# A change to a kernel

A Trainium2 kernel in Tile. Each change is traced through the code before it is run; then its result is given, and at the end why.

## The inputs

From the reference program:

~~~python
D_MODEL = 1024
BATCH = 1
SEQ = 256
DEPTH = 2
CHUNK = 64
Q_BLOCK = 128
PLE_DIM = 256
MIX_WIDTH = D_MODEL // 2
POOL_WINDOWS = (2, 4, 8, 16)
POOL_GROUPS = len(POOL_WINDOWS)
POOL_GROUP_DIM = MIX_WIDTH // POOL_GROUPS
CONV_WIDTH = 3
ATTN_HEADS = 4
ATTN_HEAD_DIM = MIX_WIDTH // (2 * ATTN_HEADS)
ATTN_V_DIM = 2 * ATTN_HEAD_DIM
ATTN_QK_WIDTH = ATTN_HEADS * 2 * ATTN_HEAD_DIM
ATTN_V_WIDTH = ATTN_HEADS * ATTN_V_DIM
N_BRANCHES = 3
D_IN = 4 * MIX_WIDTH + 2 * ATTN_QK_WIDTH + ATTN_V_WIDTH + N_BRANCHES * D_MODEL
D_FF = 4 * D_MODEL
EPS = 1e-6
NEG_INF = -1e30
kernel_name = 'hybrid_pool_conv_diffattn_block'
_drawn_inputs = setup_inputs
def setup_inputs(seed: int = 0) -> dict:
    key = jax.random.key(seed)
    ks = jax.random.split(key, 24)
    nrm = lambda k, shape, s: jax.random.normal(k, shape, jnp.float32) * s
    gain = lambda k, shape: 1.0 + 0.1 * jax.random.normal(k, shape, jnp.float32)
    L = DEPTH
    return {
        'x': nrm(ks[0], (BATCH, SEQ, D_MODEL), 1.0),
        'p': nrm(ks[1], (DEPTH, BATCH, SEQ, PLE_DIM), 1.0),
        'norm_mix_g': gain(ks[2], (L, D_MODEL)),
        'w_in': nrm(ks[3], (L, D_MODEL, D_IN), D_MODEL ** -0.5),
        'pool_w': nrm(ks[4], (L, POOL_GROUPS, POOL_GROUP_DIM, POOL_GROUP_DIM), POOL_GROUP_DIM ** -0.5),
        'pool_scale': gain(ks[5], (L, MIX_WIDTH)),
        'conv_w': nrm(ks[6], (L, CONV_WIDTH, MIX_WIDTH), CONV_WIDTH ** -0.5),
        'q_norm_g': gain(ks[7], (L, ATTN_HEAD_DIM)),
        'k_norm_g': gain(ks[8], (L, ATTN_HEAD_DIM)),
        'lam_q1': nrm(ks[9], (L, ATTN_HEAD_DIM), 0.1),
        'lam_k1': nrm(ks[10], (L, ATTN_HEAD_DIM), 0.1),
        'lam_q2': nrm(ks[11], (L, ATTN_HEAD_DIM), 0.1),
        'lam_k2': nrm(ks[12], (L, ATTN_HEAD_DIM), 0.1),
        'sub_norm_g': gain(ks[13], (L, ATTN_V_DIM)),
        'w_pool_out': nrm(ks[14], (L, MIX_WIDTH, D_MODEL), MIX_WIDTH ** -0.5),
        'w_conv_out': nrm(ks[15], (L, MIX_WIDTH, D_MODEL), MIX_WIDTH ** -0.5),
        'w_attn_out': nrm(ks[16], (L, ATTN_V_WIDTH, D_MODEL), ATTN_V_WIDTH ** -0.5),
        'w_o': nrm(ks[17], (L, D_MODEL, D_MODEL), D_MODEL ** -0.5),
        'norm_mlp_g': gain(ks[18], (L, D_MODEL)),
        'w_up': nrm(ks[19], (L, D_MODEL, D_FF), D_MODEL ** -0.5),
        'w_down': nrm(ks[20], (L, D_FF, D_MODEL), D_FF ** -0.5),
        'norm_ple_g': gain(ks[21], (L, D_MODEL)),
        'w_ple_gate': nrm(ks[22], (L, D_MODEL, D_MODEL), D_MODEL ** -0.5),
        'w_ple_proj': nrm(ks[23], (L, PLE_DIM, D_MODEL), PLE_DIM ** -0.5),
    }
def setup_inputs(seed=0):
    import zlib
    import numpy as np
    out = dict(_drawn_inputs(seed))
    spreads = {}
    factors = {'lam_q1': 6.337, 'lam_q2': 4.043, 'norm_ple_g': 3.686}
    for name, (base, spread) in spreads.items():
        noise = np.random.default_rng([zlib.crc32(name.encode()), seed]).standard_normal(out[name].shape)
        drawn = base * np.exp(spread * noise) if base else spread * noise
        out[name] = __import__('jax').numpy.asarray(drawn.astype(out[name].dtype))
    for name, factor in factors.items():
        out[name] = (out[name] * factor).astype(out[name].dtype)
    return out
~~~

## The kernel

This version passes the check below. Parts that the changes do not touch are left out, as marked.

~~~python
import math
from contextlib import ExitStack
import concourse.bass as bass
import concourse.tile as tile
from concourse import mybir
from concourse._compat import with_exitstack
F32 = mybir.dt.float32
F32R = mybir.dt.float32r
AF = mybir.ActivationFunctionType
ALU = mybir.AluOpType
AX = mybir.AxisListType
P = 128
S = 256
NT = S // P
D = 1024
KD = D // P
DEPTH = 2
MIX = 512
FF = 4096
PLE = 256
NH = 4
HD = 64
EPS = 1e-6
NEG = -1e30
WINDOWS = (2, 4, 8, 16)
PAD = 16
UNIT = 1024
WARM = 10
UNIT_COLS = {"A": 512, "B": 256, "C": 128, "P": 512}
A_IN, C_X, C_B, C_C, Q, K, V, GATE = (MIX * i for i in range(8))
PC_GMIX, PC_GMLP, PC_GPLE = 0, 8, 16
PC_PSCALE = 24
PC_CONV = 28
PC_QG, PC_KG, PC_SG = 40, 41, 42
PC_N = 44
CC_ID = 0
CC_INV = P
CC_N = P + 4 * PAD
def weight_plan():
    plan = []
    for i in range(DEPTH):
        def a(name, ks, c):
            plan.extend(("A", name, i, k, c) for k in ks)
        def b(name, ks, cs):
            plan.extend(("B", name, i, k, c) for c in cs for k in ks)
        full, half, low, high = (0, 2, 4, 6), (0, 2), (0, 2), (4, 6)
        for ks in (low, high):
            a("w_in", ks, Q)
            a("w_in", ks, K)
        b("w_in", (0, 4), (A_IN, A_IN + 256))
        a("w_in", full, V)
        plan.append(("P", "", i, 0, 0))
        for c in (C_X, C_C, C_B):
            b("w_in", (0, 4), (c, c + 256))
        for f in range(2):
            a("w_in", full, GATE + f * 512)
        for f in range(2):
            a("w_pool_out", half, f * 512)
        for br, nm in ((1, "w_conv_out"), (2, "w_attn_out")):
            for f in range(2):
                a("w_in", full, GATE + br * D + f * 512)
                a(nm, half, f * 512)
        for ks in (low, high):
            for f in range(2):
                a("w_o", ks, f * 512)
        a("w_ple_proj", (0,), 0)
        for k in (0, 4):
            b("w_up", (k,), (0, 256))
        for j in range(1, 9):
            if j < 8:
                plan.extend(("C", "w_up", i, 0, c) for c in range(j * 512, (j + 1) * 512, P))
            for f in range(2):
                a("w_down", (4 * j - 4, 4 * j - 2), f * 512)
        a("w_ple_proj", (0,), 512)
        for f in range(2):
            a("w_ple_gate", full, f * 512)
    return plan
class WeightStream:
    STAGE_BUFS = 3
    AHEAD = 4
    def __init__(self, ctx, tc, w):
        self.nc = tc.nc
        self.w = w
        self.plan = weight_plan()
        self.stage_pool = ctx.enter_context(tc.tile_pool(name="wstage", bufs=self.STAGE_BUFS))
        self.part_pool = ctx.enter_context(tc.tile_pool(name="wpart", bufs=self.AHEAD + 1))
        self.keep_pool = ctx.enter_context(tc.tile_pool(name="wkeep", bufs=1))
        self.stage = {}
        self.parts = {}
        self.next_dma = 0
        self.next_split = 0
        self.pos = 0
    def load(self, parts=1, between=None):
        if self.next_dma < len(self.plan):
            t = self.stage_pool.tile([P, 2 * UNIT], F32, tag="stage", name="stage")
            src = self.w[self.next_dma // 2]
            n = 2 * UNIT // parts
            for c in range(0, 2 * UNIT, n):
                self.nc.sync.dma_start(out=t[:, c:c + n], in_=src[:, c:c + n])
                if between is not None and c == n:
                    between()
            for u in range(2):
                self.stage[self.next_dma + u] = t[:, u * UNIT:(u + 1) * UNIT]
            self.next_dma += 2
    def prefetch(self, upto, between=None):
        while self.next_split < min(len(self.plan), upto):
            u = self.next_split
            src = self.stage.pop(u)
            pool, tag = (self.keep_pool, "keep") if self.plan[u][0] == "P" else (self.part_pool, "w")
            hi = pool.tile([P, UNIT], F32R, tag=f"{tag}hi", name="whi")
            lo = pool.tile([P, UNIT], F32R, tag=f"{tag}lo", name="wlo")
            self.parts[u] = (hi, lo)
            step = UNIT // 2 if u < 2 else UNIT
            for c in range(0, UNIT, step):
                cs = slice(c, c + step)
                self.nc.scalar.copy(out=hi[:, cs], in_=src[:, cs])
                self.nc.vector.tensor_sub(out=lo[:, cs], in0=src[:, cs], in1=hi[:, cs].bitcast(F32))
                if between is not None and c == 0:
                    between()
            self.next_split += 1
            if u % 2 == 1:
                self.load()
    def take(self, kind, name, layer, k, c):
        assert self.plan[self.pos] == (kind, name, layer, k, c), (self.plan[self.pos], (kind, name, layer, k, c))
        self.prefetch(self.pos + 1 + self.AHEAD)
        hi, lo = self.parts.pop(self.pos)
        self.pos += 1
        n = UNIT_COLS[kind]
        return hi.rearrange("p (k n) -> p k n", n=n), lo.rearrange("p (k n) -> p k n", n=n)
@with_exitstack
def kernel_body(
    ctx: ExitStack,
    tc: tile.TileContext,
    x: bass.AP,
    xT: bass.AP,
# ... lines 136 to 140 left out
):
    nc = tc.nc
    const = ctx.enter_context(tc.tile_pool(name="const", bufs=1))
    ws = WeightStream(ctx, tc, w)
    u8 = ctx.enter_context(tc.tile_pool(name="u8", bufs=4))
    u4 = ctx.enter_context(tc.tile_pool(name="u4", bufs=10))
    u2 = ctx.enter_context(tc.tile_pool(name="u2", bufs=16))
    sm = ctx.enter_context(tc.tile_pool(name="sm", bufs=4))
    ps_acc = ctx.enter_context(tc.tile_pool(name="ps_acc", bufs=4, space=bass.MemoryType.PSUM))
    ps_bp = ctx.enter_context(tc.tile_pool(name="ps_bp", bufs=4, space=bass.MemoryType.PSUM))
    def acc_tile():
        return ps_acc.tile([P, 512], F32, tag="acc", name="acc")
    def acc_pair():
        return [acc_tile() for _ in range(NT)]
    def bp_tile():
        return ps_bp.tile([P, 2, S], F32, tag="bp", name="bp")
    def tr_tile():
        return ps_bp.tile([P, 512], F32, tag="bp", name="tr")
    def t8(dt=F32):
        return u8.tile([P, KD, S], dt, tag="t8", name="t8")
    def t4(dt=F32):
        return u4.tile([P, 4 * (S + PAD)], dt, tag="t4", name="t4")
    def t4v(dt=F32):
        return t4(dt)[:, 0:4 * S].rearrange("p (g t) -> p g t", t=S)
    def t2(dt=F32):
        return u2.tile([P, 512], dt, tag="t2", name="t2")
    def small(n, name):
        return sm.tile([P, n], F32, tag=name, name=name)
    h = [[const.tile([P, 512], F32, tag=f"h{t}{f}", name=f"h{t}{f}") for f in range(2)] for t in range(NT)]
    csb = const.tile([P, CC_N], F32, tag="csb", name="csb")
    par = const.tile([P, DEPTH, PC_N], F32, tag="par", name="par")
    lam_sb = const.tile([P, DEPTH, 4 * HD], F32, tag="lam_sb", name="lam_sb")
    xT_sb = t8()
    ones = const.tile([P, P], F32, tag="ones", name="ones")
    nc.gpsimd.memset(ones, 1.0)
    idle = tr_tile()
    for _ in range(WARM):
        nc.tensor.matmul(idle[:, 0:P], lhsT=ones, rhs=ones, start=True, stop=True)
    nc.scalar.dma_start(out=par, in_=params)
    warm = const.tile([P, 1], F32, tag="warm", name="warm")
    nc.scalar.copy(out=warm, in_=ones[:, 0:1])
    def load_xT(k0, k1):
        nc.sync.dma_start(out=xT_sb[:, k0:k1, :], in_=xT[:, k0:k1, :])
    load_xT(0, 1)
    ws.load(4, lambda: load_xT(1, 4))
    ws.load(2)
    load_xT(4, 8)
    ws.load()
    def load_x(f):
        for t in range(NT):
            nc.sync.dma_start(out=h[t][f], in_=x[0, t * P:(t + 1) * P, f * 512:(f + 1) * 512])
    ident = csb[:, CC_ID:CC_ID + P]
    invcnt = csb[:, CC_INV:CC_INV + 4 * PAD].rearrange("p (g t) -> p g t", t=PAD)
    mhalf = const.tile([P, 16], F32, tag="mhalf", name="mhalf")
    nc.gpsimd.memset(mhalf, -0.5)
    qT = [const.tile([P, NH, S], F32R, tag=f"qT{j}", name=f"qT{j}") for j in range(2)]
    lam = const.tile([P, DEPTH], F32, tag="lam", name="lam")
    sgs = const.tile([P, DEPTH], F32, tag="sgs", name="sgs")
    lam_init = [0.8 - 0.6 * math.exp(-0.3 * i) for i in range(DEPTH)]
    def prepare_lam(i):
        lv = lam_sb[:, i, :].rearrange("p (a b d) -> p a b d", a=2, b=2)
        pr = sm.tile([P, 2, HD], F32, tag="lampr", name="lampr", bufs=1)
        nc.vector.tensor_mul(out=pr, in0=lv[:, :, 0, :], in1=lv[:, :, 1, :])
        ls = small(2, "lams")
        nc.vector.tensor_reduce(out=ls, in_=pr, axis=AX.X, op=ALU.add)
        le = small(2, "lame")
        nc.scalar.activation(out=le, in_=ls, func=AF.Exp)
        nc.vector.tensor_sub(out=lam[:, i:i + 1], in0=le[:, 0:1], in1=le[:, 1:2])
        nc.vector.tensor_scalar_add(out=lam[:, i:i + 1], in0=lam[:, i:i + 1], scalar1=lam_init[i])
        nc.vector.tensor_scalar_mul(out=sgs[:, i:i + 1], in0=par[:, i, PC_SG:PC_SG + 1],
                                    scalar1=1.0 - lam_init[i])
    def unit_a(accs, xh, xl, name, i, k, c, kx, first, last):
        wh, wl = ws.take("A", name, i, k, c)
        order = [(t, j) for j in range(2) for t in range(NT)] if first else [(t, j) for t in range(NT) for j in range(2)]
        for t, j in order:
            tk = slice(t * P, (t + 1) * P)
            nc.tensor.matmul(accs[t], lhsT=xh[:, kx + j, tk], rhs=wh[:, j, :], start=first and j == 0, stop=False)
            nc.tensor.matmul(accs[t], lhsT=xh[:, kx + j, tk], rhs=wl[:, j, :], start=False, stop=False)
            nc.tensor.matmul(accs[t], lhsT=xl[:, kx + j, tk], rhs=wh[:, j, :], start=False, stop=last and j == 1)
    def unit_b(bp, xh, xl, name, i, k, c, kx=None):
        wh, wl = ws.take("B", name, i, k, c)
        kx = k if kx is None else kx
        for m in range(2):
            ms = slice(m * P, (m + 1) * P)
            for j in range(4):
                first = k + j == 0 and m == 0
                last = k + j == KD - 1
                nc.tensor.matmul(bp[:, m, :], lhsT=wh[:, j, ms], rhs=xh[:, kx + j, :],
                                 start=first, stop=False, skip_group_check=True)
                nc.tensor.matmul(bp[:, m, :], lhsT=wh[:, j, ms], rhs=xl[:, kx + j, :],
                                 start=False, stop=False, skip_group_check=True)
                nc.tensor.matmul(bp[:, m, :], lhsT=wl[:, j, ms], rhs=xh[:, kx + j, :],
                                 start=False, stop=last, skip_group_check=True)
    def unit_c(bank, xs, name, i, c):
        wh, wl = ws.take("C", name, i, 0, c)
        xk = [xs[k // 4][:, 2 * (k % 4):2 * (k % 4) + 2, :] for k in range(KD)]
        for k0 in range(0, KD, 4):
            for k in range(k0, k0 + 4):
                nc.tensor.matmul(bank, lhsT=wh[:, k, :], rhs=xk[k], start=k == 0, stop=False, skip_group_check=True)
            for k in range(k0, k0 + 4):
                nc.tensor.matmul(bank[:, 1, :], lhsT=wl[:, k, :], rhs=xk[k][:, 0, :], start=False, stop=k == KD - 1,
                                 skip_group_check=True)
    def stats_half(ss, f):
        for t in range(NT):
            sq = t2()
            nc.scalar.activation(out=sq, in_=h[t][f], func=AF.Square, scale=1.0 / math.sqrt(D),
                                 accum_out=ss[:, 2 * f + t:2 * f + t + 1])
    def gain_split(hi, lo, src, g):
        nc.scalar.activation(out=hi, in_=src, func=AF.Copy, scale=g)
        nc.vector.scalar_tensor_tensor(out=lo, in0=src, scalar=g, in1=hi.bitcast(F32),
                                       op0=ALU.mult, op1=ALU.subtract)
    def transpose_half(xh, xl, src, f, gain, k0=0):
        for kk in range(0, 4, 2):
            tr = tr_tile()
            for j in range(2):
                for t in range(NT):
                    nc.tensor.transpose(tr[:, j * S + t * P:j * S + (t + 1) * P],
                                        src[t][f][:, (kk + j) * P:(kk + j + 1) * P], ident)
# ... lines 259 to 262 left out
            for j in range(2):
                gain_split(xh[:, k + j - k0, :], xl[:, k + j - k0, :], tr[:, j * S:(j + 1) * S], gain[:, k + j:k + j + 1])
    def mean_eps(ss):
        me = small(2, "me")
        nc.vector.tensor_add(out=me, in0=ss[:, 0:2], in1=ss[:, 2:4])
        nc.vector.tensor_scalar_add(out=me, in0=me, scalar1=EPS)
        return me
    def rsqrt(me, n, name):
        r = small(n, name)
        nc.gpsimd.tensor_tensor(out=r, in0=me, in1=mhalf[:, 0:n], op=ALU.pow)
        return r
    def split(hi, lo, src):
        nc.scalar.copy(out=hi, in_=src)
        nc.vector.tensor_sub(out=lo, in0=src, in1=hi.bitcast(F32))
    uh, ul = t8(F32R), t8(F32R)
    def first_split(*ks):
        for k in ks:
            gain_split(uh[:, k, :], ul[:, k, :], xT_sb[:, k, :], par[:, 0, PC_GMIX + k:PC_GMIX + k + 1])
# ... lines 281 to 287 left out
    ss = small(4, "ss")
    for i in range(DEPTH):
        units = []
        side = {}
        def at(u, fn, *args):
            side.setdefault(u, []).append((fn, args))
        def add(fn, *args):
            units.append((fn, args))
            return len(units) - 1
        def add_a(accs, xs, name, ks, c, k0=0, kn=KD):
            for k in ks:
                u = add(lambda k=k: unit_a(get(accs), *xs(), name, i, k, c, k - k0, k == k0, k == k0 + kn - 2))
            return u
        tiles = {}
        def get(key):
            if key not in tiles:
                tiles[key] = (bp_tile() if key[0] == "bp" else
                              [bp_tile().rearrange("p m t -> p (m t)") for _ in range(NT)] if key[0] == "bpair" else
                              acc_pair())
            return tiles[key]
        st = {"u": (uh, ul), "ss": ss}
        last_layer = i == DEPTH - 1
        def mix_stats():
            me = mean_eps(st["ss"])
            st["rstd"] = rsqrt(me, 2, "rstd")
            rs2 = small(2, "rstdsq")
            nc.vector.reciprocal(out=rs2, in_=me)
            st["rstdsq"] = rs2
# ... lines 316 to 331 left out
        def bcast_rstd():
            rb_ps = tr_tile()
            for t in range(NT):
                dg = sm.tile([P, P], F32, tag="diag", name="diag", bufs=2)
# ... lines 336 to 343 left out
        def qk_stats(nm, t):
            sq = t2()
            nc.scalar.activation(out=sq, in_=tiles[(nm,)][t], func=AF.Square, scale=1.0 / math.sqrt(HD))
            ms = small(8, "qms")
            nc.vector.tensor_reduce(out=ms, in_=sq.rearrange("p (g d) -> p g d", d=HD), axis=AX.X, op=ALU.add)
            nc.vector.tensor_scalar(out=ms, in0=ms, scalar1=st["rstdsq"][:, t:t + 1], scalar2=EPS,
                                    op0=ALU.mult, op1=ALU.add)
            qkr[nm, t] = rsqrt(ms, 8, "qrs")
        def qk_scale(nm, t):
            r = qkr[nm, t]
            nc.vector.tensor_scalar_mul(out=r, in0=r, scalar1=st["rstd"][:, t:t + 1])
            qs = t2()
            nc.vector.tensor_mul(out=qs.rearrange("p (g d) -> p g d", d=HD),
                                 in0=tiles[(nm,)][t].rearrange("p (g d) -> p g d", d=HD),
                                 in1=r.unsqueeze(2).broadcast_to([P, 8, HD]))
            qkr[nm, t] = qs
        def head_transpose(src):
            tr = tr_tile()
            for hd in range(NH):
                nc.tensor.transpose(tr[:, hd * P:(hd + 1) * P], src[:, hd * P:(hd + 1) * P], ident)
            return tr.rearrange("p (h t) -> p h t", t=P)
        def key_tiles():
            st["kp"] = [t8(F32R).rearrange("p (h a) t -> p h a t", a=2) for _ in range(2)]
            for kp in st["kp"]:
                for a in range(2):
                    nc.gpsimd.memset(kp[(1 - a) * HD:(2 - a) * HD, :, a, :].bitcast(F32), 0.0)
        def qk_transpose(nm, t):
            tk = slice(t * P, (t + 1) * P)
            tr = head_transpose(qkr.pop((nm, t)))
            if nm == "q":
                gain_split(qT[0][:, :, tk], qT[1][:, :, tk], tr, par[:, i, PC_QG:PC_QG + 1])
                return
            for a in range(2):
                rows = slice(a * HD, (a + 1) * HD)
                gain_split(*[kp[rows, :, a, tk] for kp in st["kp"]], tr[rows], par[rows, i, PC_KG:PC_KG + 1])
# ... lines 379 to 392 left out
        def add_b(nm, c0, evac):
            for m in range(2):
                for k in (0, 4):
                    u = add(lambda m=m, k=k: unit_b(get(("bp", nm, m)), *xu(), "w_in", i, k, c0 + 256 * m))
                at(u, lambda m=m: evac(m, tiles.pop(("bp", nm, m))))
            return u
        W = S + PAD
        def padded(pad):
            v = t4().rearrange("p (g t) -> p g t", t=W)
            nc.gpsimd.memset(v[:, :, PAD - pad:PAD], 0.0)
            return v
        def evac_a(m, bp):
            if m == 0:
                st["ap"] = padded(PAD)
            nc.vector.tensor_mul(out=st["ap"][:, 2 * m:2 * m + 2, PAD:], in0=bp, in1=st["rbc"])
# ... lines 408 to 410 left out
        def evac_v():
            for t, a in enumerate(tiles.pop(("v",))):
                vt = t2()
                nc.scalar.activation(out=vt, in_=a, func=AF.Copy, scale=st["rstd"][:, t:t + 1])
                vs.append(vt)
        at(u_v, evac_v)
        def take_kept():
            parts = ws.take("P", "", i, 0, 0)
            st["pw"] = [v[:, 0, :].rearrange("p (g c) -> p g c", c=P) for v in parts]
            st["p"] = [v[:, 1, :].rearrange("p (k t) -> p k t", t=S) for v in parts]
# ... lines 421 to 461 left out
        def probs_start(key, t, heads):
            pend[key] = (t, heads, *probs(t, heads))
        def probs_end(key):
            combine(*pend.pop(key))
# ... lines 466 to 482 left out
        def att_values(t):
            nb = t + 1
            oa[t] = acc_tile()
            for hd in range(NH):
                for b in range(nb):
                    jb = hd * nb + b
                    nc.tensor.matmul(oa[t][:, hd * P:(hd + 1) * P], lhsT=aT[t][:, jb * P:(jb + 1) * P],
                                     rhs=vs[b][:, hd * P:(hd + 1) * P], start=b == 0, stop=b == nb - 1)
# ... lines 491 to 499 left out
        def att_scale(t):
            r = yt[t]
            nc.vector.tensor_mul(out=r, in0=r, in1=z1[t])
            y = t2()
            nc.vector.tensor_mul(out=y.rearrange("p (g d) -> p g d", d=P),
                                 in0=oa.pop(t).rearrange("p (g d) -> p g d", d=P),
                                 in1=r.unsqueeze(2).broadcast_to([P, NH, P]))
            yt[t] = y
        def att_out(t):
            if "yc" not in st:
                st["yc"] = (t4v(F32R), t4v(F32R))
            tk = slice(t * P, (t + 1) * P)
            gain_split(st["yc"][0][:, :, tk], st["yc"][1][:, :, tk], head_transpose(yt.pop(t)), sgs[:, i:i + 1])
# ... lines 513 to 522 left out
        at(u_att + 7, att_out, 1)
        def evac_x(m, bp):
            if m == 0:
                st["z"] = padded(2)
            nc.vector.tensor_mul(out=st["z"][:, 2 * m:2 * m + 2, PAD:], in0=bp, in1=st["rbc2"])
        def evac_c(m, bp):
            zs = st["z"][:, 2 * m:2 * m + 2, PAD:]
            nc.vector.tensor_mul(out=zs, in0=bp, in1=zs)
        def evac_b(m, bp):
            if m == 0:
                st["b"] = t4v()
            nc.vector.tensor_mul(out=st["b"][:, 2 * m:2 * m + 2, :], in0=bp, in1=st["rbc"])
        add_b("x", C_X, evac_x)
        add_b("c", C_C, evac_c)
        u_b = add_b("b", C_B, evac_b)
        def window(step):
            if step == 0:
                st["sa"] = t4().rearrange("p (g t) -> p g t", t=W)
                st["sb"] = t4().rearrange("p (g t) -> p g t", t=W)
            src, dst = [(st["ap"], st["sa"]), (st["sa"], st["sb"]), (st["sb"], st["sa"]), (st["sa"], st["sb"])][step]
            n = 1 << step
            nc.vector.tensor_add(out=dst[:, step:, 2 * n - 1:W], in0=src[:, step:, 2 * n - 1:W],
                                 in1=src[:, step:, n - 1:W - n])
# ... lines 546 to 589 left out
        def conv_gate(m):
            if m == 0:
                st["yb"] = (t4v(F32R), t4v(F32R))
            ms = slice(2 * m, 2 * m + 2)
            nc.vector.tensor_mul(out=st["cv"][:, ms, :], in0=st["b"][:, ms, :], in1=st["cv"][:, ms, :])
            split(st["yb"][0][:, ms, :], st["yb"][1][:, ms, :], st["cv"][:, ms, :])
# ... lines 596 to 601 left out
        def gate(br, f):
            for t, a in enumerate(tiles.pop(("g", br, f))):
                sig[br, t, f] = t2()
                nc.scalar.activation(out=sig[br, t, f], in_=a, func=AF.Sigmoid, scale=st["rstd"][:, t:t + 1])
        def merge(br, f):
            for t, a in enumerate(tiles.pop(("p", br, f))):
                sg = sig.pop((br, t, f))
                nc.vector.tensor_mul(out=sg, in0=a, in1=sg)
                if br == 0:
                    mg[t][f] = sg
                else:
                    nc.vector.tensor_add(out=mg[t][f], in0=mg[t][f], in1=sg)
        def merge_t(f):
            if f == 0:
                st["m"] = (t8(F32R), t8(F32R))
            transpose_half(*st["m"], mg, f, None)
        def add_gate(br, f):
            at(add_a(("g", br, f), xu, "w_in", (0, 2, 4, 6), GATE + br * D + f * 512), gate, br, f)
        def add_proj(br, f, nm, key):
            u = add_a(("p", br, f), lambda: st[key], nm, (0, 2), f * 512, 0, 4)
            at(u, merge, br, f)
            return u
        for f in range(2):
            add_gate(0, f)
# ... lines 626 to 633 left out
        def residual(f):
            for t, a in enumerate(tiles.pop(("o", f))):
                nc.vector.tensor_add(out=h[t][f], in0=a, in1=h[t][f])
        def mlp_norm(f):
            if f == 0:
                st["x"] = []
                st["ss"] = small(4, "ss")
            st["x"].append(t8(F32R))
            parts = [st["x"][f].rearrange("p (k a) t -> p k a t", a=2)[:, :, a, :] for a in range(2)]
            transpose_half(*parts, h, f, par[:, i, PC_GMLP:PC_GMLP + KD], 4 * f)
        for ks in ((0, 2), (4, 6)):
            for f in range(2):
                u = add_a(("o", f), lambda: st["m"], "w_o", ks, f * 512)
                if ks[0]:
                    at(u, residual, f)
                    at(u + 1, mlp_norm, f)
                    at(u + 3, lambda f=f: stats_half(st["ss"], f))
        def mlp_stats():
            st["r2"] = small(2, "r2")
            nc.vector.reciprocal(out=st["r2"], in_=mean_eps(st["ss"]))
        at(u + 5, mlp_stats)
        pj = {}
        def evac_p(key, f):
            for t, a in enumerate(tiles.pop(key)):
                pj[t, f] = t2()
                nc.scalar.copy(out=pj[t, f], in_=a)
        u = add_a(("pj", 0), lambda: st["p"], "w_ple_proj", (0,), 0, 0, 2)
        at(u, evac_p, ("pj", 0), 0)
        def relu_sq(m):
            if m == 0:
                st["s", 0] = (t4v(F32R), t4v(F32R))
            sh, sl = st["s", 0]
            ms = slice(2 * m, 2 * m + 2)
            r = t2().rearrange("p (m t) -> p m t", t=S)
            nc.vector.tensor_scalar_max(out=r, in0=tiles.pop(("bp", "up", 0, m)), scalar1=0.0)
            s2 = t2().rearrange("p (m t) -> p m t", t=S)
            nc.scalar.activation(out=sh[:, ms, :], in_=r, func=AF.Square)
            nc.scalar.activation(out=s2, in_=r, func=AF.Square)
            nc.vector.tensor_sub(out=sl[:, ms, :], in0=s2, in1=sh[:, ms, :].bitcast(F32))
        def relu_sq_c(j, m):
            if m == 0:
                st["s", j] = (t4v(F32R), t4v(F32R))
            sh, sl = st["s", j]
            bank = tiles.pop(("bp", "up", j, m))
            z, s2 = t2()[:, 0:S], t2()[:, 0:S]
            nc.scalar.copy(out=z, in_=bank[:, 1, :])
            nc.vector.tensor_add(out=z, in0=bank[:, 0, :], in1=z)
            nc.vector.scalar_tensor_tensor(out=s2, in0=z, scalar=0.0, in1=z, op0=ALU.max, op1=ALU.mult)
            split(sh[:, m, :], sl[:, m, :], s2)
        def first_up(m, k):
            xs = st["x"][k // 4].rearrange("p (k a) t -> p k a t", a=2)
            unit_b(get(("bp", "up", 0, m)), xs[:, :, 0, :], xs[:, :, 1, :], "w_up", i, k, 256 * m, 0)
        def add_down(j, f):
            for k in (0, 2):
                u = add(lambda k=k: unit_a(get(("d", f)), *st["s", j], "w_down", i, 4 * j + k, f * 512, k,
                                           j == 0 and k == 0, j == 7 and k == 2))
            return u
        def mlp_residual(f):
            for t, a in enumerate(tiles.pop(("d", f))):
                nc.vector.scalar_tensor_tensor(out=h[t][f], in0=a, scalar=st["r2"][:, t:t + 1], in1=h[t][f],
                                               op0=ALU.mult, op1=ALU.add)
        def ple_norm(f):
            if f == 0:
                st["e"] = (t8(F32R), t8(F32R))
                st["ss"] = small(4, "ss")
            transpose_half(*st["e"], h, f, par[:, i, PC_GPLE:PC_GPLE + KD])
        for k in (0, 4):
            for m in range(2):
                u = add(first_up, m, k)
                if k:
                    at(u, relu_sq, m)
        for j in range(1, 9):
            if j < 8:
                for m in range(4):
                    u = add(lambda j=j, m=m: unit_c(get(("bp", "up", j, m)), st["x"], "w_up", i, j * 512 + P * m))
                    at(u, relu_sq_c, j, m)
            for f in range(2):
                u = add_down(j - 1, f)
                if j == 8:
                    at(u, mlp_residual, f)
                    at(u + 1, ple_norm, f)
                    at(u + 3, lambda f=f: stats_half(st["ss"], f))
        def ple_stats():
            st["rstd"] = rsqrt(mean_eps(st["ss"]), 2, "rstd")
        at(u + 4, ple_stats)
        u = add_a(("bpair", "pj", 1), lambda: st["p"], "w_ple_proj", (0,), 512, 0, 2)
        at(u, evac_p, ("bpair", "pj", 1), 1)
        def ple_cols(t, f, a, c, n):
            cs = slice(c, c + n)
            sg = t2()[:, 0:n]
            nc.scalar.activation(out=sg, in_=a, func=AF.Sigmoid, scale=st["rstd"][:, t:t + 1])
            nc.vector.tensor_mul(out=sg, in0=sg, in1=pj[t, f][:, cs])
            nc.vector.tensor_add(out=h[t][f][:, cs], in0=h[t][f][:, cs], in1=sg)
            if last_layer:
                nc.sync.dma_start(out=out[0, t * P:(t + 1) * P, f * 512 + c:f * 512 + c + n], in_=h[t][f][:, cs])
        def ple_out(f):
            for t, a in enumerate(tiles.pop(("e", f))):
                ple_cols(t, f, a, 0, 512)
        def next_norm(f):
            if f == 0:
                st["nu"] = (t8(F32R), t8(F32R))
                st["ss"] = small(4, "ss")
            transpose_half(*st["nu"], h, f, par[:, i + 1, PC_GMIX:PC_GMIX + KD])
            stats_half(st["ss"], f)
        tail = []
        def tail_units(ks):
            if not tail:
                tail.extend((t, c, n, acc_tile()) for t, c, n in ((0, 0, 512), (1, 0, 256), (1, 256, 256)))
            parts = [(k, *ws.take("A", "w_ple_gate", i, k, 512)) for k in ks]
            eh, el = st["e"]
            for t, c, n, a in tail:
                tk, cs = slice(t * P, (t + 1) * P), slice(c, c + n)
                for k, wh, wl in parts:
                    for j in range(2):
                        for lhs, rhs in ((eh, wh), (eh, wl), (el, wh)):
                            nc.tensor.matmul(a[:, 0:n], lhsT=lhs[:, k + j, tk], rhs=rhs[:, j, cs],
                                             start=k + j == 0 and lhs is eh and rhs is wh,
                                             stop=k + j == KD - 1 and lhs is el)
                if ks[-1] == KD - 2:
                    for o in range(0, n, 256):
                        ple_cols(t, 1, a[:, o:o + 256], c + o, 256)
        for f in range(2):
            if last_layer and f == 1:
                for ks in ((0,), (2,), (4, 6)):
                    add(tail_units, ks)
                break
            u = add_a(("e", f), lambda: st["e"], "w_ple_gate", (0, 2, 4, 6), f * 512)
            at(u, ple_out, f)
            if not last_layer:
                at(u + 1, next_norm, f)
        for u in range(len(units) + 8):
            if u < len(units):
                fn, args = units[u]
                fn(*args)
            for fn, args in side.pop(u, []):
                fn(*args)
        if not last_layer:
            uh, ul = st["nu"]
            ss = st["ss"]
def _pack(inp):
    import numpy as np
    units = []
    for kind, name, i, k, c in weight_plan():
        if kind == "P":
            units.append(np.concatenate([inp["pool_w"][i].transpose(1, 0, 2).reshape(P, 4 * P),
                                         inp["p"][i, 0].T.reshape(2, P, S).transpose(1, 0, 2).reshape(P, 2 * S)],
                                        axis=1))
            continue
        wt = inp[name][i]
        nc_ = UNIT_COLS[kind]
        nk = UNIT // nc_
        blk = wt[k * P:(k + nk) * P, c:c + nc_].reshape(nk, P, nc_).transpose(1, 0, 2)
        units.append(blk.reshape(P, UNIT))
    w = np.stack(units).reshape(-1, 2, P, UNIT).transpose(0, 2, 1, 3).reshape(-1, P, 2 * UNIT)
    def cols(v):
        return v.reshape(-1, P).T
    pars = []
    for i in range(DEPTH):
        qk2 = [np.tile(inp[nm][i], 2)[:, None] for nm in ("q_norm_g", "k_norm_g")]
        pars.append(np.concatenate(
            [cols(inp[nm][i]) for nm in ("norm_mix_g", "norm_mlp_g", "norm_ple_g", "pool_scale")]
            + [cols(inp["conv_w"][i][j]) for j in range(3)]
            + qk2
            + [cols(inp["sub_norm_g"][i]), np.zeros((P, 1), np.float32)], axis=1))
    params = np.stack(pars, axis=1)
    lamv = np.stack([inp[nm] for nm in ("lam_q1", "lam_k1", "lam_q2", "lam_k2")], axis=1).reshape(1, DEPTH, 4 * HD)
    lamv = np.tile(lamv, (P, 1, 1))
    inv = np.stack([1.0 / np.minimum(np.arange(PAD) + 1, win) for win in WINDOWS]).astype(np.float32)
    consts = np.concatenate([np.eye(P, dtype=np.float32), np.tile(inv.reshape(1, -1), (P, 1))], axis=1)
    xT = inp["x"][0].T.reshape(KD, P, S).transpose(1, 0, 2)
    return {"x": inp["x"], "xT": xT, "w": w, "params": params, "lamv": lamv, "consts": consts}
def kernel(**inputs):
    import numpy as _np
    import concourse.bacc as _bacc
    import concourse.tile as _tile
    from concourse import mybir as _mybir
    from concourse.bass_utils import run_bass_kernel_spmd as _run
    nc = _bacc.Bacc("TRN2", target_bir_lowering=False, num_devices=1)
    packed = _pack({n: _np.asarray(a) for n, a in inputs.items()})
    arrays, args = {}, []
    for name, a in packed.items():
        a = _np.ascontiguousarray(a)
        arrays[f"in_{name}_dram"] = a
        args.append(nc.dram_tensor(f"in_{name}_dram", a.shape, _mybir.dt.from_np(a.dtype), kind="ExternalInput").ap())
    args.append(nc.dram_tensor("out_0_dram", (1, S, D), F32, kind="ExternalOutput").ap())
    with _tile.TileContext(nc, schedule_with_timeline_sim=True) as tc:
        kernel_body(tc, *args)
    r = _run(nc, [arrays], core_ids=[0])
    return r.results[0]["out_0_dram"]
~~~

## The check

Each version is built for the chip and then run in the instruction-level simulator with its race detector on. The run must end, and the outputs must be finite and agree with the reference within bounds. A version can fail by a data race, a semaphore race, a deadlock, NaN or inf, wrong values, a read of memory that it has not written, or a refusal by the build. The simulator fills memory that was never written with NaN and refuses most reads of bytes that still belong to an earlier tile. Tile gives a tile its slot at its first write; tiles of one tag take their slots in the order in which the code first writes them, while other ready work may be reordered; a deadlock over slots is found when the kernel is built.

## Change 1, to the kernel above

~~~diff
--- before.py
+++ after.py
@@ -26,7 +26,19 @@
 PAD = 16
 UNIT = 1024
 WARM = 10
-UNIT_COLS = {"A": 512, "B": 256, "C": 128, "P": 512}
+UNIT_COLS = {"A": 512, "B": 256, "C": 128, "P": 512, "S": 512}
+GROUPS = (0, 4)
+def mlp_order():
+    order = []
+    for j in range(0, 8, 4):
+        order += [("up", b, m) for b in (j, j + 1) for m in range(4)]
+        ups = [[("up", b, m), ("up", b, m + 1)] for b in (j + 2, j + 3) for m in (0, 2)]
+        downs = [[("down", b, f)] for b in (j + 2, j + 3) for f in range(2)]
+        prods = [("S", j, n) for n in (1, 5, 3, 6, 7, 2, 4)]
+        for n, step in enumerate(ups + downs):
+            order += step
+            order += prods[n:n + 1]
+    return order
 A_IN, C_X, C_B, C_C, Q, K, V, GATE = (MIX * i for i in range(8))
 PC_GMIX, PC_GMLP, PC_GPLE = 0, 8, 16
 PC_PSCALE = 24
@@ -66,15 +78,43 @@
         a("w_ple_proj", (0,), 0)
         for k in (0, 4):
             b("w_up", (k,), (0, 256))
-        for j in range(1, 9):
-            if j < 8:
-                plan.extend(("C", "w_up", i, 0, c) for c in range(j * 512, (j + 1) * 512, P))
-            for f in range(2):
-                a("w_down", (4 * j - 4, 4 * j - 2), f * 512)
+        for what, j, n in mlp_order():
+            if what == "up" and j:
+                plan.append(("C", "w_up", i, 0, j * 512 + n * P))
+            elif what == "down":
+                a("w_down", (4 * j, 4 * j + 2), n * 512)
+            elif what == "S":
+                plan.extend(("S", n, i, k, j) for k in (0, 2))
         a("w_ple_proj", (0,), 512)
         for f in range(2):
             a("w_ple_gate", full, f * 512)
     return plan
+def quarter(i, j, h, f):
+    return tuple(("A", "w_down", i, 4 * (j + h) + k, 512 * f) for k in (0, 2))
+def transfer_plan():
+    out = []
+    plan = weight_plan()
+    u = 0
+    while u < len(plan):
+        if plan[u][0] != "S":
+            n = 2 if u + 1 < len(plan) and plan[u + 1][0] != "S" else 1
+            out.append((tuple(range(u, u + n)), tuple(plan[u:u + n])))
+        else:
+            n = 2
+            _, prod, i, _, j = plan[u]
+            at = {1: (0, 0), 3: (1, 1), 2: (1, 0)}.get(prod)
+            out.append(((u, u + 1), at and quarter(i, j, *at)))
+        u += n
+    return out
+def weight_blocks():
+    place = {}
+    for _, block in transfer_plan():
+        if block:
+            place.setdefault(block, len(place))
+    for i in range(DEPTH):
+        for j in GROUPS:
+            place.setdefault(quarter(i, j, 0, 1), len(place))
+    return place
 class WeightStream:
     STAGE_BUFS = 3
     AHEAD = 4
@@ -82,26 +122,60 @@
         self.nc = tc.nc
         self.w = w
         self.plan = weight_plan()
+        self.transfers = transfer_plan()
+        self.place = weight_blocks()
+        self.last_unit = {units[-1]: n for n, (units, _) in enumerate(self.transfers)}
         self.stage_pool = ctx.enter_context(tc.tile_pool(name="wstage", bufs=self.STAGE_BUFS))
         self.part_pool = ctx.enter_context(tc.tile_pool(name="wpart", bufs=self.AHEAD + 1))
         self.keep_pool = ctx.enter_context(tc.tile_pool(name="wkeep", bufs=1))
+        self.new_sums = None
+        self.sums = {}
         self.stage = {}
         self.parts = {}
         self.next_dma = 0
         self.next_split = 0
         self.pos = 0
     def load(self, parts=1, between=None):
-        if self.next_dma < len(self.plan):
-            t = self.stage_pool.tile([P, 2 * UNIT], F32, tag="stage", name="stage")
-            src = self.w[self.next_dma // 2]
-            n = 2 * UNIT // parts
-            for c in range(0, 2 * UNIT, n):
+        while self.next_dma < len(self.transfers):
+            units, block = self.transfers[self.next_dma]
+            self.next_dma += 1
+            kind, prod, i, _, j = self.plan[units[0]]
+            size = len(units) * UNIT
+            if kind == "S" and prod == 1:
+                if i not in self.sums:
+                    self.sums[i] = self.new_sums()
+                t, second = self.sums[i]
+            elif block:
+                t = self.stage_pool.tile([P, 2 * UNIT], F32, tag="stage", name="stage")
+            else:
+                t = self.sums[i][prod == 7]
+            for n, u in enumerate(units):
+                self.stage[u] = t[:, n * UNIT:(n + 1) * UNIT]
+            if not block:
+                continue
+            src = self.w[self.place[block]]
+            n = size // parts
+            for c in range(0, size, n):
                 self.nc.sync.dma_start(out=t[:, c:c + n], in_=src[:, c:c + n])
                 if between is not None and c == n:
                     between()
-            for u in range(2):
-                self.stage[self.next_dma + u] = t[:, u * UNIT:(u + 1) * UNIT]
-            self.next_dma += 2
+            if kind == "S" and prod == 1:
+                self.nc.sync.dma_start(out=second, in_=self.w[self.place[quarter(i, j, 0, 1)]])
+            return
+    def add_to(self, t, i, j, h, f):
+        self.nc.gpsimd.dma_start(out=t, in_=self.w[self.place[quarter(i, j, h, f)]], accum_op=ALU.add)
+    def sums_after(self, u):
+        kind, prod, i, k, j = self.plan[u]
+        if kind != "S" or k != 2:
+            return
+        fst, snd = self.sums[i]
+        if prod == 1:
+            self.nc.vector.tensor_add(out=fst, in0=fst, in1=snd)
+            self.add_to(snd, i, j, 1, 1)
+        elif prod == 5:
+            self.add_to(fst, i, j, 1, 1)
+        elif prod == 6:
+            self.add_to(fst, i, j, 1, 0)
     def prefetch(self, upto, between=None):
         while self.next_split < min(len(self.plan), upto):
             u = self.next_split
@@ -118,7 +192,8 @@
                 if between is not None and c == 0:
                     between()
             self.next_split += 1
-            if u % 2 == 1:
+            self.sums_after(u)
+            if u in self.last_unit and self.transfers[self.last_unit[u]][1]:
                 self.load()
     def take(self, kind, name, layer, k, c):
         assert self.plan[self.pos] == (kind, name, layer, k, c), (self.plan[self.pos], (kind, name, layer, k, c))
@@ -164,6 +239,7 @@
         return t4(dt)[:, 0:4 * S].rearrange("p (g t) -> p g t", t=S)
     def t2(dt=F32):
         return u2.tile([P, 512], dt, tag="t2", name="t2")
+    ws.new_sums = lambda: [t8().rearrange("p k t -> p (k t)") for _ in range(2)]
     def small(n, name):
         return sm.tile([P, n], F32, tag=name, name=name)
     h = [[const.tile([P, 512], F32, tag=f"h{t}{f}", name=f"h{t}{f}") for f in range(2)] for t in range(NT)]
@@ -211,12 +287,24 @@
                                     scalar1=1.0 - lam_init[i])
     def unit_a(accs, xh, xl, name, i, k, c, kx, first, last):
         wh, wl = ws.take("A", name, i, k, c)
-        order = [(t, j) for j in range(2) for t in range(NT)] if first else [(t, j) for t in range(NT) for j in range(2)]
+        begins = first if isinstance(first, tuple) else (first,) * NT
+        order = [(t, j) for j in range(2) for t in range(NT)] if begins[0] else [(t, j) for t in range(NT) for j in range(2)]
         for t, j in order:
             tk = slice(t * P, (t + 1) * P)
-            nc.tensor.matmul(accs[t], lhsT=xh[:, kx + j, tk], rhs=wh[:, j, :], start=first and j == 0, stop=False)
-            nc.tensor.matmul(accs[t], lhsT=xh[:, kx + j, tk], rhs=wl[:, j, :], start=False, stop=False)
-            nc.tensor.matmul(accs[t], lhsT=xl[:, kx + j, tk], rhs=wh[:, j, :], start=False, stop=last and j == 1)
+            for n, (lhs, rhs) in enumerate(((xh, wh), (xh, wl), (xl, wh))):
+                nc.tensor.matmul(accs[t], lhsT=lhs[:, kx + j, tk], rhs=rhs[:, j, :],
+                                 start=begins[t] and j == 0 and n == 0, stop=last and j == 1 and n == 2,
+                                 skip_group_check=isinstance(first, tuple))
+    def unit_s(bank, xh, xl, prod, i, k, j, started):
+        wh, wl = ws.take("S", prod, i, k, j)
+        for n in range(2):
+            first = k + n == 0 and not started
+            nc.tensor.matmul(bank, lhsT=xh[:, k + n, :], rhs=wh[:, n, :], start=first, stop=False,
+                             skip_group_check=True)
+            nc.tensor.matmul(bank, lhsT=xh[:, k + n, :], rhs=wl[:, n, :], start=False, stop=False,
+                             skip_group_check=True)
+            nc.tensor.matmul(bank, lhsT=xl[:, k + n, :], rhs=wh[:, n, :], start=False, stop=k + n == 3,
+                             skip_group_check=True)
     def unit_b(bp, xh, xl, name, i, k, c, kx=None):
         wh, wl = ws.take("B", name, i, k, c)
         kx = k if kx is None else kx
@@ -651,6 +739,8 @@
         def mlp_stats():
             st["r2"] = small(2, "r2")
             nc.vector.reciprocal(out=st["r2"], in_=mean_eps(st["ss"]))
+            st["nr2"] = small(2, "nr2")
+            nc.vector.tensor_scalar_mul(out=st["nr2"], in0=st["r2"], scalar1=-1.0)
         at(u + 5, mlp_stats)
         pj = {}
         def evac_p(key, f):
@@ -659,6 +749,12 @@
                 nc.scalar.copy(out=pj[t, f], in_=a)
         u = add_a(("pj", 0), lambda: st["p"], "w_ple_proj", (0,), 0, 0, 2)
         at(u, evac_p, ("pj", 0), 0)
+        def square(j, ms):
+            if j - j % 2 not in GROUPS:
+                return t2()[:, 0:S * (ms.stop - ms.start)].rearrange("p (m t) -> p m t", t=S)
+            if ms.start == 0:
+                st["f", j] = t4v()
+            return st["f", j][:, ms, :]
         def relu_sq(m):
             if m == 0:
                 st["s", 0] = (t4v(F32R), t4v(F32R))
@@ -666,7 +762,7 @@
             ms = slice(2 * m, 2 * m + 2)
             r = t2().rearrange("p (m t) -> p m t", t=S)
             nc.vector.tensor_scalar_max(out=r, in0=tiles.pop(("bp", "up", 0, m)), scalar1=0.0)
-            s2 = t2().rearrange("p (m t) -> p m t", t=S)
+            s2 = square(0, ms)
             nc.scalar.activation(out=sh[:, ms, :], in_=r, func=AF.Square)
             nc.scalar.activation(out=s2, in_=r, func=AF.Square)
             nc.vector.tensor_sub(out=sl[:, ms, :], in0=s2, in1=sh[:, ms, :].bitcast(F32))
@@ -675,7 +771,7 @@
                 st["s", j] = (t4v(F32R), t4v(F32R))
             sh, sl = st["s", j]
             bank = tiles.pop(("bp", "up", j, m))
-            z, s2 = t2()[:, 0:S], t2()[:, 0:S]
+            z, s2 = t2()[:, 0:S], square(j, slice(m, m + 1))[:, 0, :]
             nc.scalar.copy(out=z, in_=bank[:, 1, :])
             nc.vector.tensor_add(out=z, in0=bank[:, 0, :], in1=z)
             nc.vector.scalar_tensor_tensor(out=s2, in0=z, scalar=0.0, in1=z, op0=ALU.max, op1=ALU.mult)
@@ -683,10 +779,78 @@
         def first_up(m, k):
             xs = st["x"][k // 4].rearrange("p (k a) t -> p k a t", a=2)
             unit_b(get(("bp", "up", 0, m)), xs[:, :, 0, :], xs[:, :, 1, :], "w_up", i, k, 256 * m, 0)
+        begun = set()
+        def begin(t, f):
+            if (t, f) in begun:
+                return False
+            begun.add((t, f))
+            return True
         def add_down(j, f):
             for k in (0, 2):
                 u = add(lambda k=k: unit_a(get(("d", f)), *st["s", j], "w_down", i, 4 * j + k, f * 512, k,
-                                           j == 0 and k == 0, j == 7 and k == 2))
+                                           tuple(begin(t, f) for t in range(NT)), j == 7 and k == 2))
+            return u
+        ops = {}
+        def operands(j, step):
+            t0, t1 = slice(0, P), slice(P, S)
+            even, odd = st["f", j], st["f", j + 1]
+            d = t2().rearrange("p (k t) -> p k t", t=P)
+            if step == 0:
+                nc.vector.tensor_sub(out=d, in0=odd[:, :, t1], in1=even[:, :, t1])
+            elif step == 1:
+                nc.vector.scalar_tensor_tensor(out=d, in0=ops["d", 0], scalar=-1.0, in1=even[:, :, t0],
+                                               op0=ALU.mult, op1=ALU.subtract)
+            elif step == 2:
+                nc.vector.tensor_add(out=d, in0=odd[:, :, t0], in1=ops["d", 1])
+            else:
+                nc.vector.tensor_sub(out=d, in0=even[:, :, t0], in1=even[:, :, t1])
+            ops["d", step] = d
+            parts = [t2(F32R).rearrange("p (k t) -> p k t", t=P) for _ in range(2)]
+            split(*parts, d)
+            ops[(5, 6, 3, 7)[step]] = parts
+            if step == 3:
+                for n in range(4):
+                    ops.pop(("d", n))
+                st.pop(("f", j))
+                st.pop(("f", j + 1))
+        def product(j, n, k):
+            half = {1: (0, 0), 2: (0, 1), 4: (1, 1)}.get(n)
+            if half:
+                parts = [v[:, :, half[0] * P:(half[0] + 1) * P] for v in st["s", j + half[1]]]
+            else:
+                parts = ops[n]
+            into = {2: (0, 0), 3: (0, 1), 4: (1, 0)}.get(n)
+            if into:
+                t, f = into
+                unit_s(get(("d", f))[t], *parts, n, i, k, j, k > 0 or not begin(t, f))
+            elif n == 5:
+                unit_s(get(("bp", "five"))[:].rearrange("p m t -> p (m t)"), *parts, n, i, k, j, False)
+            else:
+                unit_s(get(("bp", "chain"))[:].rearrange("p m t -> p (m t)"), *parts, n, i, k, j, n > 1)
+        def residual_part(t, f, src, r):
+            nc.vector.scalar_tensor_tensor(out=h[t][f], in0=src, scalar=st[r][:, t:t + 1], in1=h[t][f],
+                                           op0=ALU.mult, op1=ALU.add)
+        def product_out(n):
+            if n == 5:
+                ops["five"] = t2()
+                nc.scalar.copy(out=ops["five"], in_=tiles.pop(("bp", "five")).rearrange("p m t -> p (m t)"))
+                return
+            chain = tiles[("bp", "chain")].rearrange("p m t -> p (m t)")
+            if n == 1:
+                residual_part(0, 0, chain, "r2")
+                return
+            v = ops["five"] if n == 7 else t2()
+            nc.vector.tensor_add(out=v, in0=chain, in1=ops["five"])
+            if n == 7:
+                residual_part(1, 0, chain, "r2")
+                tiles.pop(("bp", "chain"))
+                ops.pop("five")
+            residual_part(n == 7, 1, v, "nr2")
+        def add_product(j, n):
+            for k in (0, 2):
+                u = add(product, j, n, k)
+            if n in (1, 5, 6, 7):
+                at(u, product_out, n)
             return u
         def mlp_residual(f):
             for t, a in enumerate(tiles.pop(("d", f))):
@@ -702,17 +866,21 @@
                 u = add(first_up, m, k)
                 if k:
                     at(u, relu_sq, m)
-        for j in range(1, 9):
-            if j < 8:
-                for m in range(4):
-                    u = add(lambda j=j, m=m: unit_c(get(("bp", "up", j, m)), st["x"], "w_up", i, j * 512 + P * m))
-                    at(u, relu_sq_c, j, m)
-            for f in range(2):
-                u = add_down(j - 1, f)
-                if j == 8:
-                    at(u, mlp_residual, f)
-                    at(u + 1, ple_norm, f)
-                    at(u + 3, lambda f=f: stats_half(st["ss"], f))
+        for what, j, n in mlp_order():
+            if what == "up" and j:
+                u = add(lambda j=j, m=n: unit_c(get(("bp", "up", j, m)), st["x"], "w_up", i, j * 512 + P * m))
+                at(u, relu_sq_c, j, n)
+                if j - 1 in GROUPS and n == 3:
+                    for step in range(4):
+                        at(u + 1 + step, operands, j - 1, step)
+            elif what == "down":
+                u = add_down(j, n)
+                if j == 7:
+                    at(u, mlp_residual, n)
+                    at(u + 1, ple_norm, n)
+                    at(u + 3, lambda f=n: stats_half(st["ss"], f))
+            elif what == "S":
+                add_product(j, n)
         def ple_stats():
             st["rstd"] = rsqrt(mean_eps(st["ss"]), 2, "rstd")
         at(u + 4, ple_stats)
@@ -772,19 +940,20 @@
             ss = st["ss"]
 def _pack(inp):
     import numpy as np
-    units = []
-    for kind, name, i, k, c in weight_plan():
+    def unit(kind, name, i, k, c):
         if kind == "P":
-            units.append(np.concatenate([inp["pool_w"][i].transpose(1, 0, 2).reshape(P, 4 * P),
-                                         inp["p"][i, 0].T.reshape(2, P, S).transpose(1, 0, 2).reshape(P, 2 * S)],
-                                        axis=1))
-            continue
-        wt = inp[name][i]
+            return np.concatenate([inp["pool_w"][i].transpose(1, 0, 2).reshape(P, 4 * P),
+                                   inp["p"][i, 0].T.reshape(2, P, S).transpose(1, 0, 2).reshape(P, 2 * S)],
+                                  axis=1)
         nc_ = UNIT_COLS[kind]
         nk = UNIT // nc_
-        blk = wt[k * P:(k + nk) * P, c:c + nc_].reshape(nk, P, nc_).transpose(1, 0, 2)
-        units.append(blk.reshape(P, UNIT))
-    w = np.stack(units).reshape(-1, 2, P, UNIT).transpose(0, 2, 1, 3).reshape(-1, P, 2 * UNIT)
+        blk = inp[name][i][k * P:(k + nk) * P, c:c + nc_].reshape(nk, P, nc_).transpose(1, 0, 2)
+        return blk.reshape(P, UNIT)
+    w = np.zeros((len(weight_blocks()), P, 2, UNIT), np.float32)
+    for block, n in weight_blocks().items():
+        for u, what in enumerate(block):
+            w[n, :, u] = unit(*what)
+    w = w.reshape(-1, P, 2 * UNIT)
     def cols(v):
         return v.reshape(-1, P).T
     pars = []
~~~

### Trace

1. The hunks, in order.
 - `mlp_order` and `GROUPS`: new schedule of up, down and S units.
 - `weight_plan`: S units, two per product (k 0 and 2).
 - `quarter`, `transfer_plan`, `weight_blocks`: transfers, some without DRAM data.
 - `WeightStream.load`, `sums_after`, `prefetch`: two t8 tiles per layer hold weight sums, changed by a vector add and by accumulating gpsimd DMAs.
 - `unit_a`: a tuple of begins. `unit_s`: new, 12 matmuls per product over two units.
 - `mlp_stats`: adds `nr2`. `square`: keeps s in t4 tiles `st["f", j]`.
 - `begin`, `operands`, `product`, `product_out`, `add_product`: t2 operands, bp banks "five" and "chain", acc pairs ("d", f).
 - MLP loop: walks `mlp_order`. `_pack`: packs blocks in place order.

2. Schedule by hand. For j=0: up 0 and up 1 (4 each), then up(2,0..1), S1; up(2,2..3), S5; up(3,0..1), S3; up(3,2..3), S6; down(2,0), S7; down(2,1), S2; down(3,0), S4; down(3,1). For j=4 the same with 6 and 7: down(6,0), S7; down(6,1), S2; down(7,0), S4; down(7,1). The plan and the MLP loop both walk this list, so `take`'s assert is met: `("S", n, i, k, j)` against `ws.take("S", prod, i, k, j)`.

3. Is the algebra right? Let A11, A12 be t0 of even and odd, A21, A22 be t1, and B11..B22 the w_down quarters. S1: A11·B11. After it, `tensor_add(out=fst, in0=fst, in1=snd)` gives B11+B12, and `add_to(snd, i, j, 1, 1)` gives B12+B22. S5: (A22−A21)(B11+B12). Then fst becomes B11+B12+B22. S6: (A21−A22−A11) times that. Then fst gains B21 for S4, which is A22 times all four. S3: (A12+A21−A22−A11)·B22. S7: (A11−A21)(B12+B22). S2: A12·B21.
 - C12 = P3−(P1+P6+P5) = A12·B22 + A11·B12.
 - C21 = P1+P6+P7+P4 = A21·B11 + A22·B21, and it needs P4.
 - C22 = −(P1+P6+P7+P5) = A21·B12 + A22·B22.
 - C11 = P1+P2.
 The signs in `operands` and the use of `nr2` agree. The algebra holds if every product reaches its output.

4. Do the weight sums live in valid bytes at each read? `load` makes the pair at prod 1, writes fst and `second` by DMA, and later S transfers without a block only alias `self.sums[i][prod == 7]`. The prod 1 transfer is loaded about three transfers ahead, near the split of unit s−5 and so near take s−9. x1 is written after the ple_proj unit, s−11, so x0, x1 and then the sums follow in that order in the t8 tag's four slots; the m pair was last read by w_o before them. Group 4 reuses the same tiles: 12 units lie between the two S4 units and the next S1, so its load comes in the code after S4's split, and Tile orders the overwrite. The accumulating DMAs are on gpsimd, where accumulate is allowed, and each touches tiles that Tile tracks. This closes.

5. Pools. t4, 10 slots: s0, f0, s1, f1 are 6, s2 makes 8, s3 makes 10, and f0 and f1 end at operands step 3 while s0 ends at S1. t2, 16 slots: two pj, eight operand parts, five, and transient d, z and v; d0 and d1 end by step 2, so the peak stays within 16. bp, 4 slots: chain, five and one or two up banks. acc, 4 slots: two d pairs. No cycle shows.

6. Does "chain" accumulate properly between reads? `n > 1` makes S6 and S7 run with start False on the same tile as S1, and nothing else writes that bank; the bits set by S1 remain, since only TensorE changes them. The Trainium skill's PSUM page permits a synchronised read of a partial sum mid-group. S5 starts its own bank. `residual_part(n == 7, 1, v, "nr2")` indexes with a bool, which is 0 or 1. This closes.

7. Start flags of ("d", f). Layer trip, j=0: S3 begins (0,1) on d1[0]; down(2,0) begins (0,0) and (1,0); down(2,1) gets begins (False, True) and starts only t=1. S2 and S4 of j=0 find their entries begun and use start False on the live pair. Correct.

8. Last trip: does the pair still exist when the final S units reach it? `if j == 7: at(u, mlp_residual, n)` attaches the residual to the last unit of down(7, n). The unit loop runs `fn(*args)` and then at once the side list of u. `mlp_residual(0)` does `tiles.pop(("d", f))`, so ("d", 0) leaves `tiles` right after down(7,0).
 - By step 2 the next units are S4 of j=4, k=0 and k=2. There `into = {2: (0, 0), 3: (0, 1), 4: (1, 0)}.get(n)` gives t=1, f=0, and `get(("d", f))[t]` finds no key and calls `acc_pair()`: a fresh pair.
 - `begin(1, 0)` returns False, as down(2,0) entered it, so `started` is True and `start=first` is False for all 12 matmuls. They write into a new tile whose bank kept its bits from an earlier tile, so the products are added to leftover sums.
 - Who reads that tile? `add_product` attaches `product_out` only for `n in (1, 5, 6, 7)`. No later code pops ("d", 0) in this layer. The result is dropped.

9. Could the residual run after S4 by some reordering? No. The pop is Python done while tracing, and the residual reads the old pair, to which S4 adds nothing. The loss is fixed on every schedule. h[1][0] therefore lacks A22(B11+B12+B21+B22) of group 4 in both layers: all 512 columns of tokens 128–255, times r2. By step 3, P1+P6+P7 leaves −A22(B11+B12+B22) uncancelled, besides the missing A22·B21. That is as large as the MLP terms themselves, not a rounding matter, and `ple_norm(0)`, the gates and layer 1 carry it on.

10. Other f: S3 of j=4 into (0,1) comes before down(7,1), and S2 of j=4 into (0,0) comes before down(7,0). Only S4 is late. The slot for the orphan is free once `mlp_residual(0)` has read the old pair, while d1 holds two; the unused tile of the fresh pair is never written and so takes no slot. No deadlock follows.

11. How does it show? The orphan matmuls add where old bits are set, which touches leftover bytes of an earlier tile; a simulator that counts such an add as a read would refuse there. The passing `unit_b` writes its m=1 columns first with start False after m=0 cleared the bits, which shows that accumulating into a tile's own unwritten columns is accepted, but it does not settle the case of set bits. The leftover data is finite and is read by nobody, so no NaN reaches the output from it.

12. Weighing. The algebra, sums, slots and bank sharing close. Step 8 does not: the fourth product of the second group lands in a fresh pair, after its own pair is evacuated, certain in each layer. The forecast is finite but wrong values in h[1][0] and everything after; a refusal at the orphan accumulation is the second possibility.

Verdict before the run: it gives wrong values (chance of passing: 3 in 100).

### Result

The version read memory that it had not written, or went out of bounds.

~~~text
RuntimeError: Attempt to read data for psum tensor acc_3731 (id: 112) accessed memory that's potentially conflicting with
  - acc_2792 (line 227, id: 92)
~~~

## Trying a fix

Step 8: `acc_3731`, id 112, is the orphan pair's t=1 tile, read by S4's adding matmuls. `acc_2792`, id 92, is the popped ("d", 0) pair's t=0 tile; 16 up banks, chain and five lie between. S4 must precede the residual.

~~~diff
--- before.py
+++ after.py
@@ -876,10 +876,11 @@
             elif what == "down":
                 u = add_down(j, n)
-                if j == 7:
-                    at(u, mlp_residual, n)
-                    at(u + 1, ple_norm, n)
-                    at(u + 3, lambda f=n: stats_half(st["ss"], f))
             elif what == "S":
-                add_product(j, n)
+                u = add_product(j, n)
+            if (what, j, n) in (("S", 4, 4), ("down", 7, 1)):
+                f = int(what == "down")
+                at(u, mlp_residual, f)
+                at(u + 1, ple_norm, f)
+                at(u + 3, lambda f=f: stats_half(st["ss"], f))
         def ple_stats():
             st["rstd"] = rsqrt(mean_eps(st["ss"]), 2, "rstd")
~~~

The ("d", 0) pair now stays in `tiles` until S4's second unit, so no fresh pair is made and all four products reach h. The two residuals lie two units apart, as in the passing kernel, and four acc slots hold both pairs. `ple_stats` still counts from down(7,1). What remains is a fault hidden behind this one, in the accumulating DMAs, the t2 slots or the rounding of the seven products. Chance of passing: 80 in 100.

The patched version passed the check.

The patched version passed, so moving `mlp_residual(0)` behind product 4 of the second group cures the fault; it was not run on a chip. Placing product 4 before `down(7, 0)` in `mlp_order` would also put it ahead of the residual.

## Why change 1 failed

The Trainium skill's PSUM page gives the deciding rule: a matmul without the start flag adds wherever the written bit is set. The orphan's bank had been written over its full width, so its bits were set, and the first add reads bytes that still belong to an earlier tile. Before the change, the unit with `mlp_residual` was the last to accumulate into its pair.

A chip would be harmed (not run): product 4 of the second group would add to stale sums in a tile that nothing reads, so `h[1][0]` would lose that term.

The trace in hindsight. Step 8 found the cause correctly. The forecast went wrong in steps 11 and 12. Step 11 left open whether an add where old bits are set counts as a read, and argued from `unit_b`, whose second half is written after its own bank's bits were cleared and therefore overwrites. That case says nothing about set bits. The stated check already "refuses most reads of bytes that still belong to an earlier tile"; with the PSUM rule and step 8's own "bank kept its bits", this points to the refusal. Step 12 then ranked wrong values first, though the refusal stops the run at the orphan matmul, before any output is compared. The missing term that step 9 works out is a real consequence, but no run shows it. The algebra and the twelve-unit gap recount as stated, and the patched version's pass agrees with them.

To carry over. When work is reordered around a PSUM tile looked up by key, check that every accumulating product precedes the pop of that key. A flag that still says "begun" on a fresh tile makes the first matmul run without the start flag. Where the bank's written bits are still set, it adds to, and so reads, the earlier tile's bytes, which the check meets before any wrong output.
